# A change to a kernel

A Trainium2 kernel in Tile. Each change is traced through the code before it is run; then its result is given, and at the end why.

## The inputs

From the reference program:

~~~python
D_MODEL = 1024
BATCH = 1
SEQ = 512
DEPTH = 1
DEC_BATCH = 1
DEC_SEQ = 2048
PAST_LEN = 128
GRID_W = 64
D_MIX = D_MODEL
HEAD_DIM = 64
NA_HEADS = 4
NA_ROWS = 8
NA_COLS = 16
NA_WIDTH = NA_HEADS * HEAD_DIM
FN_GROUPS = 4
FN_GROUP_DIM = 64
FN_WIDTH = FN_GROUPS * FN_GROUP_DIM
MLA_HEADS = 4
MLA_Q_LORA = 256
MLA_KV_LORA = 128
MLA_NOPE = 64
MLA_ROPE = 32
MLA_V = 64
MLA_WIDTH = MLA_HEADS * MLA_V
MLA_Q_BLOCK = 128
ROPE_THETA = 10000.0
SGU_HEADS = 4
SGU_HEAD_DIM = 64
SGU_WIDTH = SGU_HEADS * SGU_HEAD_DIM
SGU_CHUNK = 128
D_IN = 3 * NA_WIDTH + FN_WIDTH + MLA_Q_LORA + MLA_KV_LORA + MLA_ROPE + 2 * SGU_WIDTH
D_FF = 2816
CONV_WIDTH = 3
ALPHA = (2 * DEPTH) ** 0.25
BETA = (8 * DEPTH) ** -0.25
LN_EPS = 1e-5
RMS_EPS = 1e-6
kernel_name = 'hymba_natten_fnet_mla_gmlp_encoder'
_drawn_inputs = setup_inputs
def setup_inputs(seed: int = 0) -> dict:
    key = jax.random.key(seed)
    ks = jax.random.split(key, 23)
    def nrm(k, shape, scale):
        return jax.random.normal(k, shape, jnp.float32) * scale
    L = DEPTH
    return {
        'x_prompt': nrm(ks[0], (BATCH, SEQ, D_MODEL), 1.0),
        'x_sample': nrm(ks[1], (DEC_BATCH, DEC_SEQ, D_MODEL), 1.0),
        'emb_ln_g': 1.0 + nrm(ks[2], (D_MODEL,), 0.05),
        'emb_ln_b': nrm(ks[3], (D_MODEL,), 0.02),
        'w_in': nrm(ks[4], (L, D_MODEL, D_IN), D_MODEL ** -0.5),
        'na_rpb': nrm(ks[5], (L, NA_HEADS, 2 * NA_ROWS - 1, 2 * NA_COLS - 1), 0.1),
        'mla_q_g': 1.0 + nrm(ks[6], (L, MLA_Q_LORA), 0.05),
        'w_uq': nrm(ks[7], (L, MLA_Q_LORA, MLA_HEADS, MLA_NOPE + MLA_ROPE), MLA_Q_LORA ** -0.5),
        'mla_kv_g': 1.0 + nrm(ks[8], (L, MLA_KV_LORA), 0.05),
        'w_ukv': nrm(ks[9], (L, MLA_KV_LORA, MLA_HEADS, MLA_NOPE + MLA_V), MLA_KV_LORA ** -0.5),
        'sgu_ln_g': 1.0 + nrm(ks[10], (L, SGU_WIDTH), 0.05),
        'sgu_ln_b': nrm(ks[11], (L, SGU_WIDTH), 0.02),
        'sgu_w': nrm(ks[12], (L, SGU_HEADS, SGU_CHUNK, SGU_CHUNK), SGU_CHUNK ** -0.5),
        'sgu_b': 1.0 + nrm(ks[13], (L, SGU_HEADS, SGU_CHUNK), 0.05),
        'w_out': nrm(ks[14], (L, D_MIX, D_MODEL), BETA * D_MIX ** -0.5),
        'ln1_g': 1.0 + nrm(ks[15], (L, D_MODEL), 0.05),
        'ln1_b': nrm(ks[16], (L, D_MODEL), 0.02),
        'w_up': nrm(ks[17], (L, D_MODEL, 2 * D_FF), D_MODEL ** -0.5),
        'conv_w': nrm(ks[18], (L, CONV_WIDTH, 2 * D_FF), 0.5),
        'conv_b': nrm(ks[19], (L, 2 * D_FF), 0.02),
        'w_down': nrm(ks[20], (L, D_FF, D_MODEL), BETA * D_FF ** -0.5),
        'ln2_g': 1.0 + nrm(ks[21], (L, D_MODEL), 0.05),
        'ln2_b': nrm(ks[22], (L, D_MODEL), 0.02),
    }
def setup_inputs(seed=0):
    import zlib
    import numpy as np
    out = dict(_drawn_inputs(seed))
    spreads = {}
    factors = {'emb_ln_b': 2.767,
     'na_rpb': 34.79,
     'mla_q_g': 8.0,
     'mla_kv_g': 8.0,
     'sgu_ln_g': 25.965,
     'sgu_ln_b': 45.545,
     'sgu_b': 18.979,
     'ln1_b': 2.792,
     'conv_b': 7.609,
     'ln2_b': 2.835}
    for name, (base, spread) in spreads.items():
        noise = np.random.default_rng([zlib.crc32(name.encode()), seed]).standard_normal(out[name].shape)
        drawn = base * np.exp(spread * noise) if base else spread * noise
        out[name] = __import__('jax').numpy.asarray(drawn.astype(out[name].dtype))
    for name, factor in factors.items():
        out[name] = (out[name] * factor).astype(out[name].dtype)
    return out
~~~

## The kernel

This version passes the check below. Parts that the changes do not touch are left out, as marked.

~~~python
import math
import numpy as np
import concourse.bass as bass
import concourse.tile as tile
from concourse import mybir
from concourse.masks import make_identity
F32 = mybir.dt.float32
F32R = mybir.dt.float32r
AF = mybir.ActivationFunctionType
ALU = mybir.AluOpType
AX = mybir.AxisListType
P = 128
D = 1024
KD = D // P
SEQS = ((0, 512), (1, 2048))
D_IN = 1952
D_FF = 2816
NF = D_FF // P
GRID_W = 64
ALPHA = 2.0 ** 0.25
LN_EPS = 1e-5
RMS_EPS = 1e-6
BIG = 1e30
RO = 5
RSZ = 800
NA_TYPES = {"A": (0, 384, 0), "B": (384, 512, -4), "C": (896, 384, -4), "P": (1280, 256, 0)}
NA_COLS = 1536
CW = (0, 8, 24, 32)
FF_BLOCKS = (((1, 0, 896),), ((1, 896, 896),), ((1, 1792, 256), (0, 0, 512)))
TOK0 = (2048, 0)
KEPT = (1, 2, 3, 5, 6)
XW = 900
HW = 450
def shape_constants():
# ... lines 35 to 39 left out
    c["rope_c"] = np.tile(np.concatenate([cos.T, cos.T], axis=0), (4, 1))
    c["rope_s"] = np.tile(np.concatenate([-sin.T, sin.T], axis=0), (4, 1))
    def cs(a, b, n):
        k = (a * b) % n
        th = 2.0 * np.pi * k.astype(np.float64) / n
        return np.cos(th), np.sin(th)
    i64, i128 = np.arange(64), np.arange(128)
    C, S = cs(i64[:, None], i64[None, :], 64)
# ... lines 48 to 52 left out
    C, S = cs(i128[:, None], i128[None, :], 128)
    c["dft1"] = np.concatenate([C, -S, S, C], axis=1)
    for s, T in SEQS:
        B = T // P
        CB = P // B
        p = np.arange(P)
        C, S = cs((p % B)[:, None], i128[None, :], T)
        c[f"tw{s}"] = np.concatenate([C, C, S, -S], axis=1)
        C, S = cs(np.arange(B)[:, None], np.arange(B)[None, :], B)
# ... lines 62 to 71 left out
        off, n, _ = NA_TYPES[t]
# ... lines 73 to 83 left out
def bcast(ap, n):
    return bass.AP(ap.tensor, ap.offset, [list(ap.ap[0]), [0, n]] + [list(x) for x in ap.ap[1:]])
def rows(ap, n=P):
    return bass.AP(ap.tensor, ap.offset, [[0, n]] + [list(x) for x in ap.ap])
class Builder:
    def __init__(self, tc, I, outs):
        self.tc, self.nc, self.I, self.outs = tc, tc.nc, I, outs
        self.uid = 0
    def t(self, pool, shape, tag, dt=F32, bufs=None):
        self.uid += 1
        kw = {} if bufs is None else {"bufs": bufs}
        return pool.tile(shape, dt, tag=tag, name=f"{tag}_{self.uid}", **kw)
    def load(self, out, in_):
        self.nc.sync.dma_start(out, in_)
    def store(self, out, in_):
        self.nc.sync.dma_start(out, in_)
    def hi(self, out, src, eng):
        nc = self.nc
        if eng == "act":
            nc.scalar.copy(out, src)
        elif eng == "dve":
            nc.vector.tensor_copy(out, src)
        else:
            nc.gpsimd.tensor_scalar(out, src, 1.0, 0.0, op0=ALU.mult, op1=ALU.add)
    def split(self, src, hi, lo, hi_eng="pool", lo_eng="pool"):
        nc = self.nc
        self.hi(hi, src, hi_eng)
        e = nc.gpsimd if lo_eng == "pool" else nc.vector
        e.tensor_tensor(lo, src, hi.bitcast(F32), op=ALU.subtract)
    def evac(self, ps, hi, lo):
        self.split(ps, hi, lo, "act", "dve")
    def mm3(self, ps, wh, wl, xh, xl, first, last):
        mm = self.nc.tensor.matmul
        mm(ps, wh, xh, start=first, stop=False)
        mm(ps, wh, xl, start=False, stop=False)
        mm(ps, wl, xh, start=False, stop=last)
    def rstd(self, small, out, var, eps, scale, tag):
        nc = self.nc
        s = self.t(small, list(out.shape), tag + "s")
        nc.scalar.activation(s, var, AF.Sqrt, bias=eps, scale=scale)
        nc.vector.reciprocal(out, s)
    def moments(self, small, x, tag):
        nc = self.nc
        st = self.t(small, [P, 2, 6], tag + "st")
        for i in range(2):
            nc.vector.bn_stats(st[:, i], x[:, i * 512:(i + 1) * 512])
        mv = self.t(small, [P, 2], tag + "mv")
        nc.vector.bn_aggr(mv, st)
        r = self.t(small, [P, 1], tag + "r")
        self.rstd(small, r, mv[:, 1:2], self.eps_ln, 1.0, tag)
        return mv[:, 0:1], r
    def normalize(self, small, x, tag):
        mu, r = self.moments(small, x, tag)
        self.nc.vector.tensor_scalar(x, x, mu, r, op0=ALU.subtract, op1=ALU.mult)
    def affine(self, x, g, b, eng="pool"):
        e = self.nc.gpsimd if eng == "pool" else self.nc.vector
        e.tensor_tensor(x, x, g, op=ALU.mult)
        e.tensor_tensor(x, x, b, op=ALU.add)
    def build(self):
        tc, nc, I = self.tc, self.nc, self.I
        with tc.tile_pool(name="cst", bufs=1, reuse_waits="tile") as cst, tc.tile_pool(name="scr", bufs=1, space=bass.MemoryType.DRAM) as scr:
# ... lines 145 to 150 left out
            def const(v, tag):
                a = self.t(cst, [P, 1], tag)
                nc.vector.memset(a, v)
                return a
# ... lines 155 to 178 left out
            with tc.tile_pool(name="arena", bufs=1, reuse_waits="tile") as self.A:
                self.phase1()
                psum = tc.tile_pool(name="p2p", bufs=1, space=bass.MemoryType.PSUM, reuse_waits="tile")
                self.pp = pp = psum.__enter__()
                mps = tc.tile_pool(name="mps", bufs=2, side="right", reuse_waits="tile")
                s1 = mps.__enter__()
                with tc.tile_pool(name="ffw", bufs=1, reuse_waits="tile") as w2, \
                        tc.tile_pool(name="ffs", bufs=2, reuse_waits="tile") as s2:
# ... lines 187 to 190 left out
                with tc.tile_pool(name="mls", bufs=2, reuse_waits="tile") as ms:
# ... lines 192 to 194 left out
                    wr = tc.tile_pool(name="wring", bufs=1, side="right", reuse_waits="tile")
                    self.wr = wr.__enter__()
                    self.wr2cm = tc.tile_pool(name="wring2", bufs=1, side="right", reuse_waits="tile")
# ... lines 198 to 208 left out
    def a(self, i, shape, dt=F32):
        return self.t(self.A, shape, f"a{i}", dt)
    def phase1(self):
        tc, nc, I = self.tc, self.nc, self.I
        w_in = I["w_in"][0].rearrange("(k p) n -> p k n", p=P)
        with tc.tile_pool(name="p1w", bufs=1, reuse_waits="tile") as wp, tc.tile_pool(name="p1x", bufs=1, reuse_waits="tile") as xp, \
                tc.tile_pool(name="p1s", bufs=2, reuse_waits="tile") as sp, \
                tc.tile_pool(name="p1p", bufs=1, space=bass.MemoryType.PSUM, reuse_waits="tile") as pp:
# ... lines 217 to 222 left out
            def load_w(i):
                f, c0, n = min(i, 13), max(i - 13, 0) * P, 32 if i == 15 else P
                s0 = src_off[i]
                raw = self.t(xp, [P, KD, P], "uv", bufs=2)
                self.load(raw[:, :, :n], w_in[:, :, s0:s0 + n])
                self.split(raw[:, :, :n], wh[f][:, :, c0:c0 + n], wl[f][:, :, c0:c0 + n], "act", "dve" if i > 4 and i % 2 else "pool")
# ... lines 229 to 232 left out
            def sgu_consts():
                self.load(sg, rows(I["sgu_ln_g"][0]))
                self.load(sb, rows(I["sgu_ln_b"][0]))
                for h in range(4):
                    self.load(bsb[64 * (h % 2):64 * (h % 2) + 64, h // 2], rows(I["sgu_b"][0, h], 64))
                wraw = self.t(xp, [P, 4, P], "uv", bufs=2)
                self.load(wraw, I["sgu_w"][0].rearrange("h p q -> p h q"))
                ps = self.t(pp, [P, 4, P], "tr", bufs=2)
                for h in range(4):
                    nc.tensor.transpose(ps[:, h], wraw[:, h], self.ident)
                nc.scalar.copy(wsT, ps)
            def bias_table():
                rt = self.t(xp, [4, RSZ // 32, 32], "uv", bufs=2)
                nc.vector.memset(rt, 0.0)
                self.load(rt[:, RO:RO + 15, 0:31], I["na_rpb"][0])
                nc.vector.tensor_scalar(rt, rt, -1.0, None, op0=ALU.mult)
                self.store(self.R, rt.rearrange("h a b -> h (a b)"))
            def conv_consts():
                raw = self.t(xp, [2 * NF, 4, P], "uv", bufs=2)
                for i in range(3):
                    self.load(raw[:, i], I["conv_w"][0, i].rearrange("(f p) -> f p", p=P))
                self.load(raw[:, 3], I["conv_b"][0].rearrange("(f p) -> f p", p=P))
                ps = self.t(pp, [P, 4, 2 * NF], "tr", bufs=2)
                for i in range(4):
                    nc.tensor.transpose(ps[:, i], raw[:, i], self.ident[:2 * NF, :2 * NF])
                nc.scalar.copy(self.cc, ps)
# ... lines 259 to 302 left out
            def turn(b):
                xh, xl = [], []
                for k in range(KD):
                    ps = self.t(pp, [P, 512], "tr", bufs=2)
                    for t in range(4):
                        nc.tensor.transpose(ps[:, t * P:(t + 1) * P], xs[b][t][:, k * P:(k + 1) * P], self.ident)
                    xh.append(self.t(xp, [P, 512], "xTh", F32R, bufs=9))
                    xl.append(self.t(xp, [P, 512], "xTl", F32R, bufs=9))
                    self.evac(ps, xh[k], xl[k])
                xT[b] = xh, xl
# ... lines 313 to 403 left out
        tc, nc, I, pp = self.tc, self.nc, self.I, self.pp
# ... lines 405 to 407 left out
        def scaled(raw, g, hi, lo):
            nc.gpsimd.tensor_scalar(hi, raw, g, 0.0, op0=ALU.mult, op1=ALU.add)
            nc.vector.scalar_tensor_tensor(lo, raw, g, hi.bitcast(F32), op0=ALU.mult, op1=ALU.subtract)
        uq = I["w_uq"][0].rearrange("(k p) h e -> p k h e", p=P)
        wraw = self.a(11, [P, 3, 512])
# ... lines 413 to 466 left out
                def qproj(m):
                    ps = self.t(pp, [P, 512], "s", bufs=3)
                    for k in range(2):
                        sl = slice(m * P, (m + 1) * P)
                        self.mm3(ps, uqh[:, k, sl], uql[:, k, sl], ch[:, k], cl[:, k], k == 0, k == 1)
                    return ps
# ... lines 473 to 522 left out
    def natten(self, nxt, before, small):
        with self.tc.tile_pool(name="naw", bufs=1, reuse_waits="tile") as wp, self.tc.tile_pool(name="nas", bufs=2, reuse_waits="tile") as sp:
            yield from self.natten_body(wp, sp, nxt, before, small)
    def natten_body(self, wp, sp, ahead, before, small):
        nc, I, pp = self.nc, self.I, self.pp
# ... lines 528 to 531 left out
        CFG = [dict(T=512, nr=8, types="P", ch0=(0,), lo=1280, n=256, ilo=(0, 0), nrep=(1, 1)),
# ... lines 533 to 536 left out
        def raw(s, j, i):
            if s == 0:
                if i == 0:
                    st["raw", j] = self.a((9, 6)[j], [P, 3, 512])
                a = st["raw", j][:, i]
                self.load(a, self.z[s][2 * i + j])
                return a
            a = self.a((3, 4)[cnt["raw"] % 2], [P, CFG[s]["T"]])
            cnt["raw"] += 1
            self.load(a, self.z[s][2 * i + j])
            return a
# ... lines 548 to 591 left out
        def table(s, j, c, hh):
            C = CFG[s]
# ... lines 594 to 610 left out
        def scores(u):
            s, j, c, hh, i = u
            C = CFG[s]
# ... lines 614 to 622 left out
            E = self.t(sp, [P, 512], "E", bufs=5)
# ... lines 624 to 632 left out
        def flip(u):
            s, j, c, hh, i = u
            C = CFG[s]
# ... lines 636 to 642 left out
            E = st.pop(("E", u))
# ... lines 644 to 650 left out
        def values(s, j, c, hh):
            C = CFG[s]
# ... lines 653 to 677 left out
        def turnover():
            st["cm"].__exit__(None, None, None)
            before.__exit__(None, None, None)
            st["cm"] = self.tc.tile_pool(name="nab", bufs=2, reuse_waits="tile")
            st["pool"] = st["cm"].__enter__()
            st["big"] = True
        st["cm"] = self.tc.tile_pool(name="nap", bufs=2, reuse_waits="tile")
        st["pool"], st["big"] = st["cm"].__enter__(), False
        LAG = 3
# ... lines 687 to 724 left out
    def fourier(self, wp, sp):
        tc, nc, I, pp = self.tc, self.nc, self.I, self.pp
        def table(name, n):
            raw = self.t(sp, [P, n], "A", bufs=2)
            self.load(raw, I[name])
            hi = self.t(wp, [P, n], "h_" + name, F32R)
            lo = self.t(wp, [P, n], "l_" + name, F32R)
            self.split(raw, hi, lo)
            return hi, lo
# ... lines 734 to 736 left out
        for s, T in SEQS:
            B = T // P
            CB = P // B
            tw = self.t(wp, [P, 512], "tw", bufs=2)
            self.load(tw, I[f"tw{s}"])
            for j in range(2):
# ... lines 743 to 763 left out
                for q4 in range(2 * nct // 4):
                    Yh = self.t(sp, [P, 4, 2, P], "Yh", F32R)
                    Yl = self.t(sp, [P, 4, 2, P], "Yl", F32R)
                    for q2 in range(2):
# ... lines 768 to 776 left out
                        A = self.t(sp, [P, 2, 2, P], "A", bufs=2)
# ... lines 778 to 797 left out
    def mla(self, sp):
        nc, pp = self.nc, self.pp
        QG = 256
        units = [(s, h, g, q) for s, T in SEQS[::-1] for h in range(4) for g in range(T // QG) for q in range(2)]
        K, V, Q, E, PT, PO = {}, {}, {}, {}, {}, {}
# ... lines 803 to 806 left out
        def slot(s, name, shape, dt):
            r = rings[s][name]
            i = r[cnt[name] % len(r)]
            cnt[name] += 1
            return self.a(i, shape, dt)
        def load_k(s, h, c):
            csl = slice(c * 512, c * 512 + 512)
            raw = self.t(sp, [P, 512], "raw", bufs=3)
            self.load(raw[0:64], self.K[s][h // 2, 64 * (h % 2):64 * (h % 2) + 64, csl])
            self.load(raw[64:96], self.Kr[s][:, csl])
            if c % 2 == 0:
                K[s, h] = K.get((s, h), []) + [slot(s, "K", [96, 2, min(2, nk(s)), 512], F32R)]
            k = K[s, h][c // 2][:, :, c % 2]
            self.split(raw[0:96], k[:, 0], k[:, 1], "act", "dve" if h == 0 else "pool")
            K[s, h, c] = k
        def load_v(s, h):
# ... lines 823 to 829 left out
            for c in range(n):
                raw = self.t(sp, [P, 4, 64], "raw", bufs=3)
                self.load(raw, self.V[s][c * 512:c * 512 + 512, 64 * h:64 * h + 64].rearrange("(t p) e -> p t e", p=P))
                t4 = slice(4 * c, 4 * c + 4)
                self.split(raw, v[:, t4, 0], v[:, t4, 1], "act", "pool")
            V[s, h] = v
        def load_q(s, h, g):
            gsl = slice(g * QG, g * QG + QG)
            raw = self.t(sp, [P, QG], "raw", bufs=3)
            self.load(raw[0:64], self.Q[s][h // 2, 64 * (h % 2):64 * (h % 2) + 64, gsl])
            self.load(raw[64:96], self.Q[s][2, 32 * h:32 * h + 32, gsl])
            q = self.t(sp, [96, 2, QG], "Q", F32R, bufs=3)
            self.split(raw[0:96], q[:, 0], q[:, 1])
            Q[s, h, g] = q
        def scores(u, c):
# ... lines 845 to 857 left out
        def softmax(u):
# ... lines 859 to 861 left out
            if nk(s) > 1:
                m = self.t(sp, [P, 1], "mm", bufs=6)
                nc.vector.tensor_reduce(m, E[u][1], axis=AX.X, op=ALU.max)
            nm = self.t(sp, [P, 1], "mnm", bufs=6)
# ... lines 866 to 871 left out
        def turn(u, c):
# ... lines 873 to 879 left out
            for k in range(4):
                kk = c * 4 + k
                nc.tensor.transpose(pt[:, k], e[:, kk * P:(kk + 1) * P], self.ident)
            if c == 0 and nk(s) > 1 and q == 0:
                pf = self.t(sp, [P, 4, P], "pf", bufs=1)
                nc.scalar.copy(pf, pt)
                self.split(pf, ph, pl)
            else:
                self.evac(pt, ph, pl)
        def values(grp, c):
            s, h, g = grp
            n = nk(s)
            if c == 0:
                PO[grp] = self.t(pp, [P, QG], "o", bufs=2)
            ph, pl = PT.pop((s, h, g, c))
            for k in range(4):
                v = V[s, h][:, 4 * c + k].rearrange("p a d -> p (a d)")
                nc.tensor.matmul(PO[grp], v, ph[:, k], start=c == 0 and k == 0, stop=False)
                nc.tensor.matmul(PO[grp], v, pl[:, k], start=False, stop=c == n - 1 and k == 3)
        def finish(grp):
            s, h, g = grp
            po = PO.pop(grp)
            hb = self.t(sp, [64, QG], "mhb", bufs=1)
            nc.scalar.copy(hb, po[64:128])
            o = self.t(sp, [64, QG], "om", bufs=1)
            nc.vector.tensor_tensor(o, po[0:64], hb, op=ALU.add)
            self.store(self.mix[s][512 + 64 * h:512 + 64 * h + 64, g * QG:g * QG + QG], o)
        lag = (5, 2)
        N = len(units)
        turns, outs = {}, {}
        for i, u in enumerate(units):
            y = i + lag[u[0]]
            turns.setdefault(y, []).append(u)
            if u[3] == 1:
                outs.setdefault(y + 1, []).append(u[:3])
        seen = set()
        def once(f, *a):
            if (f, a) not in seen:
                seen.add((f, a))
                f(*a)
# ... lines 920 to 924 left out
        for x in range(max(outs) + 1):
# ... lines 926 to 928 left out
            if a:
# ... lines 930 to 937 left out
                if (g, q) == (0, 1):
                    once(load_v, s, h)
                    n = (s, h + 1) if h < 3 else (s - 1, 0)
                    if n[0] >= 0:
                        for c in range(min(2, nk(n[0]))):
                            once(load_k, *n, c)
                if s == 1 and h == 2 and (g, q) == (0, 0):
                    self.load_wout()
            for c in range(4):
                if a and c < nk(a[0]):
                    scores(a, c)
                if b and c < nk(b[0]):
                    turn(b, c)
                if p and c < nk(p[0]):
                    values(p, c)
            if a:
# ... lines 954 to 957 left out
    def wtile(self):
        return self.t(self.wr, [P, KD, P], "w", F32R, bufs=12)
    def wraw(self, src):
        raw = self.t(self.wr, [P, KD, P], "wraw", bufs=2)
        self.load(raw, src)
        return raw
    def load_wout(self):
        H = D // 2
        self.W = {}
        wo = self.I["w_out"][0].rearrange("(k p) (a n) -> p k a n", p=P, a=KD)
        flat = lambda a: a.rearrange("p k n -> p (k n)")
        rest = self.halves((10, 12))
        for k in range(KD):
            raw = flat(self.wraw(wo[:, k]))
            for h in range(2):
                u = flat(self.wtile()) if k < 6 else next(rest)
                self.split(raw[:, h * H:(h + 1) * H], u[:, :H], u[:, H:], "act", "pool")
                self.W[k, h] = u
    def halves(self, slots):
        for i in slots:
            t = self.a(i, [P, 2, D], F32R)
            for h in range(2):
                yield t[:, h]
    def place(self, t):
        return (1, t) if t < 16 else (0, t - 16)
    def mix_ops(self, t):
        s, i = self.place(t)
        raw = self.wraw(self.mix[s].rearrange("(k p) t -> p k t", p=P)[:, :, i * P:(i + 1) * P])
        o = self.a((8, 9, 11)[t % 3], [P, 2, KD, P], F32R)
        for h in range(2):
            ks = slice(h * KD // 2, (h + 1) * KD // 2)
            self.split(raw[:, ks], o[:, 0, ks], o[:, 1, ks], "act", ("dve", "pool")[h])
        return o
    def outproj_head(self):
        self.G = {}
        for t in range(2):
            self.G[t] = self.mix_ops(t)
            yield
    def outproj(self, head):
        nc, I, pp, add = self.nc, self.I, self.pp, self.add
        H = D // 2
        with self.tc.tile_pool(name="p3", bufs=2, reuse_waits="tile") as sp:
            G, W, X, NT = self.G, self.W, {}, 20
            def fetch(t):
                s, i = self.place(t)
                X[t] = self.t(sp, [P, D], "x", bufs=3)
                self.load(X[t], self.y1[s][i * P:(i + 1) * P])
            def norm(t, x):
                s, i = self.place(t)
                mu, r = self.moments(sp, x, "ln1")
                nr = self.t(sp, [P, 1], "ln1n")
                nc.vector.tensor_scalar(nr, mu, r, -1.0, op0=ALU.mult, op1=ALU.mult)
                nc.scalar.activation(x, x, AF.Identity, bias=nr, scale=r)
                add("dve", x, x, g_bc, ALU.mult)
                add("pool", x, x, b_bc, ALU.add)
                self.store(self.x2[s][i * P:(i + 1) * P], x)
            def project(t):
                x, g = X.pop(t), G.pop(t)
                ps = [self.t(pp, [P, 512], tag, bufs=3) for tag in "st"]
                for h in range(2):
                    for k in range(KD):
                        u = W[k, h]
                        self.mm3(ps[h], g[:, 0, k], g[:, 1, k], u[:, :H], u[:, H:], k == 0, k == KD - 1)
                    a = x[:, h * H:(h + 1) * H]
                    nc.vector.scalar_tensor_tensor(a, a, ALPHA, ps[h], op0=ALU.mult, op1=ALU.add)
                norm(t, x)
            fetch(0)
            for t in range(NT):
                if t + 1 < NT:
                    fetch(t + 1)
                    if t + 1 not in G:
                        G[t + 1] = self.mix_ops(t + 1)
                if t == 0:
# ... lines 1031 to 1035 left out
    def ffn_up(self):
        tc, nc, I, pp = self.tc, self.nc, self.I, self.pp
        wup = I["w_up"][0].rearrange("(k p) n -> p k n", p=P)
        cw, cb = self.cc, self.cc[:, 3]
        KH = KD // 2
        names = ("B11", "T2", "T1", "T3", "B21", "T4", "B22")
        self.fhcm = tc.tile_pool(name="fh", bufs=1, side="right", reuse_waits="tile")
        fh = self.fhcm.__enter__()
        with tc.tile_pool(name="xo", bufs=1, reuse_waits="tile") as xo, tc.tile_pool(name="fu", bufs=1, reuse_waits="tile") as sp:
            X = {}
            def add(eng, out, a, b, op):
                (nc.gpsimd if eng == "pool" else nc.vector).tensor_tensor(out, a, b, op=op)
            def half(w):
                return (w // 2 + 1) // 2 * 2
            def operand(name, k, hw, src, lo_eng):
                self.split(src, X[name, 0][:, k, :hw], X[name, 1][:, k, :hw], "act", lo_eng)
            def operands(bi):
                segs = FF_BLOCKS[bi]
                w = sum(n + 2 for _, _, n in segs)
                hw = half(w)
                src = [None] * (2 * hw)
                c = 0
                for s, t0, n in segs:
                    for row in range(max(t0 - 1, 0), min(t0 + n + 1, SEQS[s][1])):
                        src[c + row - t0 + 1] = s, row
                    c += n + 2
                halves = []
                slot = 0
                for i in range(2):
                    cols = src[i * hw:(i + 1) * hw]
                    zeros = [c for c in range(hw) if cols[c] is None]
                    pieces, c = [], 0
                    while c < hw:
                        if cols[c] is None:
                            c += 1
                            continue
                        n = 1
                        while n < P and c + n < hw and cols[c + n] == (cols[c][0], cols[c][1] + n):
                            n += 1
                        pieces.append((slot, n, c) + cols[c])
                        slot += 1
                        c += n
                    halves.append((zeros, pieces))
                for name in names:
                    for i in range(2):
                        X[name, i] = self.t(xo, [P, KH, HW], f"{name}{i}", F32R)
                for k in range(KH):
                    xs = [self.t(self.wr2, [P, 8, P], "xs", bufs=2) for _ in range(2)]
                    for h, (_, pieces) in [(h, x) for h in range(2) for x in halves]:
                        i = 0
                        while i < len(pieces):
                            at, n, c, s, row = pieces[i]
                            x2 = self.x2[s].rearrange("t (h k e) -> t h k e", h=2, k=KH)[:, h, k]
                            m = 1
                            while n == P and i + m < len(pieces) and pieces[i + m][1] == P and pieces[i + m][3:] == (s, row + m * P):
                                m += 1
                            if m > 1:
                                self.load(xs[h][:, at:at + m], x2[row:row + m * P].rearrange("(t p) e -> p t e", p=P))
                            else:
                                self.load(xs[h][:n, at], x2[row:row + n])
                            i += m
                    def quarter(h, i, tag):
                        ps = self.t(pp, [P, 512], tag, bufs=3 if tag == "t" else 2)
                        zeros, pieces = halves[i]
                        for z in zeros:
                            nc.vector.memset(ps[:, z:z + 1], 0.0)
                        for at, n, c, _, _ in pieces:
                            nc.tensor.transpose(ps[:, c:c + n], xs[h][:n, at], self.ident[:n, :n])
                        return ps[:, :hw]
                    t = [self.t(sp, [P, HW], "u", bufs=5)[:, :hw] for _ in range(4)]
                    b11 = quarter(0, 0, "o")
                    operand("B11", k, hw, b11, "dve")
                    b12 = self.t(sp, [P, HW], "u", bufs=5)[:, :hw]
                    nc.scalar.copy(b12, quarter(0, 1, "o"))
                    add("dve", t[0], b12, b11, ALU.subtract)
                    b21 = quarter(1, 0, "t")
                    operand("B21", k, hw, b21, "dve")
                    b22 = quarter(1, 1, "t")
                    add("dve", t[1], b22, t[0], ALU.subtract)
                    add("dve", t[2], b22, b12, ALU.subtract)
                    add("dve", t[3], b21, t[1], ALU.subtract)
                    operand("T1", k, hw, t[0], "pool")
                    operand("T2", k, hw, t[1], "pool")
                    operand("T3", k, hw, t[2], "pool")
                    operand("T4", k, hw, t[3], "pool")
                    operand("B22", k, hw, b22, "dve")
                return segs, w, hw
            def weights(f):
                g = self.wraw(wup[:, :, f * P:f * P + P])
                v = self.t(self.wr2, [P, KD, P], "wraw2", bufs=2)
                self.load(v, wup[:, :, (NF + f) * P:(NF + f) * P + P])
                a11, a12, a21, a22 = g[:, :KH], g[:, KH:], v[:, :KH], v[:, KH:]
                s1, s2, s3, s4 = [self.t(self.wr2, [P, KH, P], "s", bufs=4) for _ in range(4)]
                add("pool", s1, a21, a22, ALU.add)
                add("dve", s2, s1, a11, ALU.subtract)
                add("pool", s3, a11, a21, ALU.subtract)
                add("dve", s4, a12, s2, ALU.subtract)
                out = []
                for i, x in enumerate((a11, s2, s1, s3, a12, a22, s4)):
                    u = self.wtile()
                    self.split(x, u[:, :KH], u[:, KH:], "act", "dve" if f < 2 and i % 2 == 0 else "pool")
                    if i in KEPT:
                        self.store(self.wu[f, KEPT.index(i)], u.bitcast(F32).rearrange("p k n -> p (k n)"))
                    out.append(u)
                return out
            def weights_again(f):
                g = self.wraw(wup[:, :, f * P:f * P + P])
                out = []
                for i in range(7):
                    u = self.wtile()
                    if i in KEPT:
                        self.load(u.bitcast(F32).rearrange("p k n -> p (k n)"), self.wu[f, KEPT.index(i)])
                    else:
                        h = slice(0, KH) if i == 0 else slice(KH, KD)
                        self.split(g[:, h], u[:, :KH], u[:, KH:], "act", "pool")
                    out.append(u)
                return out
            def product(ps, u, name, hw, first, last):
                xh, xl = X[name, 0], X[name, 1]
                mm = nc.tensor.matmul
                for k in range(KH):
                    a, b = u[:, k], u[:, KH + k]
                    mm(ps[:, :hw], a, xh[:, k, :hw], start=first and k == 0, stop=False, skip_group_check=True)
                    mm(ps[:, :hw], a, xl[:, k, :hw], start=False, stop=False, skip_group_check=True)
                    mm(ps[:, :hw], b, xh[:, k, :hw], start=False, stop=last and k == KH - 1, skip_group_check=True)
            def conv(hb, ft, n):
                c = self.t(fh, [P, XW], "h", bufs=5)
                nc.scalar.activation(c[:, :n], hb[:, 0:n], AF.Identity, bias=cb[:, ft:ft + 1], scale=cw[:, 0, ft:ft + 1])
                nc.vector.scalar_tensor_tensor(c[:, :n], hb[:, 1:n + 1], cw[:, 1, ft:ft + 1], c[:, :n], op0=ALU.mult, op1=ALU.add)
                nc.vector.scalar_tensor_tensor(c[:, :n], hb[:, 2:n + 2], cw[:, 2, ft:ft + 1], c[:, :n], op0=ALU.mult, op1=ALU.add)
                return c
            def features(bi, f, W):
                segs, w, hw = meta[bi]
                A11, S2, S1, S3, A12, A22, S4 = W
                bank = lambda tag: self.t(pp, [P, 512], tag, bufs=3)
                tmp = lambda: self.t(sp, [P, HW], "u", bufs=5)[:, :hw]
                x = bank("s")
                product(x, A11, "B11", hw, True, False)
                p1 = tmp()
                nc.scalar.copy(p1, x[:, :hw])
                y = bank("t")
                product(y, S2, "T2", hw, True, False)
                u2 = tmp()
                add("dve", u2, y[:, :hw], p1, ALU.add)
                z = bank("s")
                product(z, S1, "T1", hw, True, False)
                product(y, S3, "T3", hw, False, False)
                u3 = tmp()
                add("dve", u3, y[:, :hw], p1, ALU.add)
                product(x, A12, "B21", hw, False, True)
                hg = self.t(fh, [P, XW], "h", bufs=5)
                hv = self.t(fh, [P, XW], "h", bufs=5)
                nc.scalar.copy(hg[:, :hw], x[:, :hw])
                add("dve", hv[:, hw:2 * hw], z[:, :hw], u3, ALU.add)
                product(y, A22, "T4", hw, False, True)
                add("dve", hv[:, :hw], y[:, :hw], p1, ALU.add)
                product(z, S4, "B22", hw, False, True)
                add("dve", hg[:, hw:2 * hw], z[:, :hw], u2, ALU.add)
                n = w - 2
                c0, c1 = conv(hg, f, n), conv(hv, NF + f, n)
                nc.scalar.activation(c0[:, :n], c0[:, :n], AF.Gelu_apprx_tanh)
                nc.vector.tensor_tensor(c0[:, :n], c0[:, :n], c1[:, :n], op=ALU.mult)
                col = 0
                for s, t0, m in segs:
                    tok = t0 + TOK0[s]
                    self.store(self.g[f][:, tok:tok + m], c0[:, col:col + m])
                    col += m + 2
            meta = {}
            down_ops = self.down_ops()
            for bi in range(len(FF_BLOCKS)):
                meta[bi] = operands(bi)
                for f in range(NF):
                    W = weights_again(f) if bi else weights(f)
                    if bi:
                        next(down_ops, None)
                        next(down_ops, None)
                    if bi == len(FF_BLOCKS) - 1 and f == NF - 1:
                        self.down_head()
                    features(bi, f, W)
    def add(self, eng, out, a, b, op):
        (self.nc.gpsimd if eng == "pool" else self.nc.vector).tensor_tensor(out, a, b, op=op)
    def wdown(self, f):
        return self.I["w_down"][0].rearrange("(f p) (a n) -> p f a n", p=P, a=KD)[:, f]
    def gdown(self, h, k0, n, p):
        return self.g.rearrange("(h f) p t -> p h f t", h=2)[:, h, k0:k0 + n, 2 * p * P:2 * (p + 1) * P]
    def down_ops(self):
        add, H, FH = self.add, D // 2, NF // 2
        flat = lambda a: a.rearrange("p k n -> p (k n)")
        for k in range(FH):
            raw = []
            for h in range(2):
                raw.append(self.t(self.wr2, [P, KD, P], "wraw2", bufs=2))
                self.load(raw[h], self.wdown(h * FH + k))
            (b11, b12), (b21, b22) = [(flat(r)[:, :H], flat(r)[:, H:]) for r in raw]
            if k:
                t1, t2, t3, t4 = [self.t(self.wr2, [P, H], "s", bufs=4) for _ in range(4)]
                add("pool", t1, b12, b11, ALU.subtract)
                add("dve", t2, b22, t1, ALU.subtract)
                add("pool", t3, b22, b12, ALU.subtract)
                add("dve", t4, b21, t2, ALU.subtract)
            for i, x in enumerate((b11, t2, t1, t3, b21, t4, b22) if k else (b11, b12, b21, b22)):
                o = self.t(self.wr2, [P, D], "xs", F32R, bufs=2)
                self.split(x, o[:, :H], o[:, H:], "act", "pool")
                self.store(self.wd[k, i], o.bitcast(F32))
                yield
    def down_unit(self, unit, k, i):
        u = unit.rearrange("p k n -> p (k n)")
        self.load(u.bitcast(F32), self.wd[k, i])
        return u
    def plain_gate(self, p, raw, ops):
        for h in range(2):
            self.load(raw[:, h], self.gdown(h, 0, 1, p))
        for i in range(4):
            self.split(raw[:, i % 2, :, i // 2 * P:(i // 2 + 1) * P], ops[i][:, 0], ops[i][:, 1], "act", "dve")
    def down_fetch(self, p, pool, tag, bufs):
        x = [self.t(pool, [P, D], tag, bufs=bufs) for _ in range(2)]
        for i in range(2):
            s, t = (1, 2 * p + i) if p < 8 else (0, 2 * p + i - 16)
            self.load(x[i], self.x2[s][t * P:(t + 1) * P])
        return x
    def down_head(self):
        wr2 = self.wr2
        self.head_w = [self.down_unit(self.wtile(), 0, i) for i in range(4)]
        raw = self.t(wr2, [P, 2, 1, 2 * P], "wraw2", bufs=2)
        ops = self.t(wr2, [P, 4, 2, 1, P], "wraw2", F32R, bufs=2)
        self.head_g = [[ops[:, i] for i in range(4)]]
        self.plain_gate(0, raw, self.head_g[0])
        self.head_x = self.down_fetch(0, wr2, "xs", 2)
        raw = self.t(wr2, [P, 2, 1, 2 * P], "s", bufs=4)
        ops = [self.t(wr2, [P, 2, 2, 1, P], "s", F32R, bufs=4) for _ in range(2)]
        self.head_g.append([ops[i // 2][:, i % 2] for i in range(4)])
        self.plain_gate(1, raw, self.head_g[1])
    def ffn_down(self):
        nc, I, pp, add = self.nc, self.I, self.pp, self.add
        FH, H = NF // 2, D // 2
        NP = 5
        chunks = [(0,)] + [(k, k + 1) for k in range(1, FH, 2)]
        place = lambda i: (1, i) if i < 16 else (0, i - 16)
        with self.tc.tile_pool(name="fd", bufs=1, reuse_waits="tile") as sp:
            cnt = [4]
            def unit():
                cnt[0] += 1
                if (cnt[0] - 1) % 18 < 12:
                    return self.wtile()
                return self.t(sp, [P, KD, P], "wd", F32R, bufs=6)
            def gate(p, ks):
                n = len(ks)
                raw = self.t(sp, [P, 2, 2, 2 * P], "graw", bufs=2)[:, :, :n]
                for h in range(2):
# ... lines 1285 to 1294 left out
                for i, x in enumerate((a11, s2, s1, s3, a12, a22, s4) if n > 1 else (a11, a12, a21, a22)):
                    o = self.t(sp, [P, 2, 2, P], "go", F32R, bufs=14)[:, :, :n]
                    self.split(x, o[:, 0], o[:, 1], "act", "pool" if i % 2 else "dve")
                    out.append(o)
                return out
            def fetch(p):
                x = self.head_x if p == 0 else self.down_fetch(p, *((sp, "x", 2 * NP - 2) if p % NP else (self.wr2, "xs", 2)))
                return x
            def epilogue(t, x):
# ... lines 1304 to 1329 left out
            def bank(tag):
                return self.t(pp, [P, 512], tag, bufs=2 if tag == "o" else 3)
            def product(ps, G, W, first, last):
                for n, u in enumerate(W):
                    uh, ul = u[:, :H], u[:, H:]
                    mm = lambda a, b, st, sp_: nc.tensor.matmul(ps, a, b, start=st, stop=sp_, skip_group_check=True)
                    mm(G[:, 0, n], uh, first and n == 0, False)
                    mm(G[:, 0, n], ul, False, False)
                    mm(G[:, 1, n], uh, False, last and n == len(W) - 1)
            def gather(a, ps, init=False):
                if init:
                    nc.vector.scalar_tensor_tensor(a, a, ALPHA, ps, op0=ALU.mult, op1=ALU.add)
                else:
                    add("dve", a, a, ps, ALU.add)
            def plain(p, G, W, init, fin):
                for i in range(2):
                    for j in range(2):
                        ps = bank("st"[j])
                        for k in range(2):
                            product(ps, G[2 * i + k], [W[0, 2 * k + j]], k == 0, k == 1)
                            if i == 1:
                                yield
                        gather(xt[p][i][:, j * H:(j + 1) * H], ps, init)
                    if fin:
                        epilogue(2 * p + i, xt[p][i])
            def combine(p, G, W, ks, init, copy, adds, fin):
                x = xt[p]
                (x11, x12), (x21, x22) = [(a[:, :H], a[:, H:]) for a in x[:2]]
                X, Y, Z = bank("s"), bank("t"), bank("o")
                prod = lambda ps, i, first, last: product(ps, G[i], [W[k, i] for k in ks], first, last)
                prod(X, 0, True, False)
                if copy:
                    x.append(self.t(s2, [P, H], "xc", bufs=NP))
                    nc.scalar.copy(x[2], X)
                else:
# ... lines 1365 to 1390 left out
            NC = len(chunks)
# ... lines 1392 to 1399 left out
            def prepare(i):
                for k in chunks[i % NC]:
                    for j in range(7 if k else 4):
                        got[i, k, j] = self.down_unit(unit(), k, j)
                        yield
            G = dict(zip(jobs, self.head_g))
            xt = {}
            for n, (i, p) in enumerate(jobs):
                c = i % NC
                ks = chunks[c]
                if 0 < n < len(jobs) - 1:
                    i2, p2 = jobs[n + 1]
                    G[i2, p2] = gate(p2, chunks[i2 % NC])
                if i == start[p]:
                    xt[p] = fetch(p)
                if n == 0:
                    self.fhcm.__exit__(None, None, None)
                    s2cm = self.tc.tile_pool(name="fd2", bufs=1, reuse_waits="tile")
# ... lines 1418 to 1423 left out
                if n == 0 or jobs[n - 1][0] != i:
                    pending = prepare(i + 1) if i + 1 < steps else iter(())
                    for _ in range(18 - (7 * len(ks) if c else 4)):
                        next(pending, None)
                last = n + 1 == len(jobs) or jobs[n + 1][0] != i
                W = {(k, j): got[i, k, j] for k in ks for j in range(7 if c else 4)}
                init, fin = i == start[p], i == start[p] + NC - 1
# ... lines 1431 to 1435 left out
                for _ in run:
                    if last:
                        next(pending, None)
                if last:
                    for _ in pending:
                        pass
            s2cm.__exit__(None, None, None)
_INS = ['x_prompt', 'x_sample', 'emb_ln_g', 'emb_ln_b', 'w_in', 'na_rpb', 'mla_q_g', 'w_uq', 'mla_kv_g', 'w_ukv',
        'sgu_ln_g', 'sgu_ln_b', 'sgu_w', 'sgu_b', 'w_out', 'ln1_g', 'ln1_b', 'w_up', 'conv_w', 'conv_b', 'w_down',
        'ln2_g', 'ln2_b']
_OUTS = [((1, 512, 1024), 'float32'), ((1, 2048, 1024), 'float32')]
def kernel(**inputs):
# ... lines 1448 to 1450 left out
    arrays, I, outs = {}, {}, []
    host = {name: np.ascontiguousarray(inputs[name]) for name in _INS}
    host.update(shape_constants())
    for name, a in host.items():
        arrays[f"in_{name}_dram"] = a
        I[name] = nc.dram_tensor(f"in_{name}_dram", a.shape, mybir.dt.from_np(a.dtype), kind="ExternalInput").ap()
    for i, (shape, dtype) in enumerate(_OUTS):
        outs.append(nc.dram_tensor(f"out_{i}_dram", shape, mybir.dt.from_np(np.dtype(dtype)), kind="ExternalOutput").ap())
# ... lines 1459 to 1463 left out
~~~

## The check

Each version is built for the chip and then run in the instruction-level simulator with its race detector on. The run must end, and the outputs must be finite and agree with the reference within bounds. A version can fail by a data race, a semaphore race, a deadlock, NaN or inf, wrong values, a read of memory that it has not written, or a refusal by the build. The simulator fills memory that was never written with NaN and refuses most reads of bytes that still belong to an earlier tile. Tile gives a tile its slot at its first write; tiles of one tag take their slots in the order in which the code first writes them, while other ready work may be reordered; a deadlock over slots is found when the kernel is built.

## Change 1, to the kernel above

~~~diff
--- before.py
+++ after.py
@@ -1048,8 +1048,9 @@
             def half(w):
                 return (w // 2 + 1) // 2 * 2
             def operand(name, k, hw, src, lo_eng):
-                self.split(src, X[name, 0][:, k, :hw], X[name, 1][:, k, :hw], "act", lo_eng)
-            def operands(bi):
+                x = X[name, k]
+                self.split(src, x[:, 0, :hw], x[:, 1, :hw], "act", lo_eng)
+            def prefetch(bi):
                 segs = FF_BLOCKS[bi]
                 w = sum(n + 2 for _, _, n in segs)
                 hw = half(w)
@@ -1076,24 +1077,31 @@
                         slot += 1
                         c += n
                     halves.append((zeros, pieces))
-                for name in names:
-                    for i in range(2):
-                        X[name, i] = self.t(xo, [P, KH, HW], f"{name}{i}", F32R)
+                staged[bi] = halves, hw, []
+                meta[bi] = segs, w, hw
+            def rows_of(bi, k):
+                halves, hw, xs = staged[bi]
+                tiles = [self.t(self.wr2, [P, 8, P], ("xs", "wraw2")[k % 2], bufs=2) for _ in range(2)]
+                xs.append(tiles)
+                for h, (_, pieces) in [(h, x) for h in range(2) for x in halves]:
+                    i = 0
+                    while i < len(pieces):
+                        at, n, c, s, row = pieces[i]
+                        x2 = self.x2[s].rearrange("t (h k e) -> t h k e", h=2, k=KH)[:, h, k]
+                        m = 1
+                        while n == P and i + m < len(pieces) and pieces[i + m][1] == P and pieces[i + m][3:] == (s, row + m * P):
+                            m += 1
+                        if m > 1:
+                            self.load(tiles[h][:, at:at + m], x2[row:row + m * P].rearrange("(t p) e -> p t e", p=P))
+                        else:
+                            self.load(tiles[h][:n, at], x2[row:row + n])
+                        i += m
+            def operands(bi):
+                halves, hw, staging = staged[bi]
                 for k in range(KH):
-                    xs = [self.t(self.wr2, [P, 8, P], "xs", bufs=2) for _ in range(2)]
-                    for h, (_, pieces) in [(h, x) for h in range(2) for x in halves]:
-                        i = 0
-                        while i < len(pieces):
-                            at, n, c, s, row = pieces[i]
-                            x2 = self.x2[s].rearrange("t (h k e) -> t h k e", h=2, k=KH)[:, h, k]
-                            m = 1
-                            while n == P and i + m < len(pieces) and pieces[i + m][1] == P and pieces[i + m][3:] == (s, row + m * P):
-                                m += 1
-                            if m > 1:
-                                self.load(xs[h][:, at:at + m], x2[row:row + m * P].rearrange("(t p) e -> p t e", p=P))
-                            else:
-                                self.load(xs[h][:n, at], x2[row:row + n])
-                            i += m
+                    xs = staging[k]
+                    for name in names:
+                        X[name, k] = self.t(xo, [P, 2, HW], f"{name}{k}", F32R)
                     def quarter(h, i, tag):
                         ps = self.t(pp, [P, 512], tag, bufs=3 if tag == "t" else 2)
                         zeros, pieces = halves[i]
@@ -1119,7 +1127,8 @@
                     operand("T3", k, hw, t[2], "pool")
                     operand("T4", k, hw, t[3], "pool")
                     operand("B22", k, hw, b22, "dve")
-                return segs, w, hw
+                    if k + 2 < KH:
+                        rows_of(bi, k + 2)
             def weights(f):
                 g = self.wraw(wup[:, :, f * P:f * P + P])
                 v = self.t(self.wr2, [P, KD, P], "wraw2", bufs=2)
@@ -1151,13 +1160,13 @@
                     out.append(u)
                 return out
             def product(ps, u, name, hw, first, last):
-                xh, xl = X[name, 0], X[name, 1]
                 mm = nc.tensor.matmul
                 for k in range(KH):
+                    xh, xl = X[name, k][:, 0, :hw], X[name, k][:, 1, :hw]
                     a, b = u[:, k], u[:, KH + k]
-                    mm(ps[:, :hw], a, xh[:, k, :hw], start=first and k == 0, stop=False, skip_group_check=True)
-                    mm(ps[:, :hw], a, xl[:, k, :hw], start=False, stop=False, skip_group_check=True)
-                    mm(ps[:, :hw], b, xh[:, k, :hw], start=False, stop=last and k == KH - 1, skip_group_check=True)
+                    mm(ps[:, :hw], a, xh, start=first and k == 0, stop=False, skip_group_check=True)
+                    mm(ps[:, :hw], a, xl, start=False, stop=False, skip_group_check=True)
+                    mm(ps[:, :hw], b, xh, start=False, stop=last and k == KH - 1, skip_group_check=True)
             def conv(hb, ft, n):
                 c = self.t(fh, [P, XW], "h", bufs=5)
                 nc.scalar.activation(c[:, :n], hb[:, 0:n], AF.Identity, bias=cb[:, ft:ft + 1], scale=cw[:, 0, ft:ft + 1])
@@ -1200,17 +1209,28 @@
                     tok = t0 + TOK0[s]
                     self.store(self.g[f][:, tok:tok + m], c0[:, col:col + m])
                     col += m + 2
-            meta = {}
+            meta, staged = {}, {}
             down_ops = self.down_ops()
+            prefetch(0)
+            rows_of(0, 0)
             for bi in range(len(FF_BLOCKS)):
-                meta[bi] = operands(bi)
+                ahead = weights_again(0) if bi else weights(0)
+                if bi == 0:
+                    rows_of(0, 1)
+                operands(bi)
+                last = bi == len(FF_BLOCKS) - 1
                 for f in range(NF):
-                    W = weights_again(f) if bi else weights(f)
-                    if bi:
-                        next(down_ops, None)
-                        next(down_ops, None)
-                    if bi == len(FF_BLOCKS) - 1 and f == NF - 1:
-                        self.down_head()
+                    W = ahead if f == 0 else weights_again(f) if bi else weights(f)
+                    if bi and f < NF - 1:
+                        for _ in range(3 if f % 2 else 2):
+                            next(down_ops, None)
+                    if f == NF - 1:
+                        if last:
+                            self.down_head()
+                        else:
+                            prefetch(bi + 1)
+                            rows_of(bi + 1, 0)
+                            rows_of(bi + 1, 1)
                     features(bi, f, W)
     def add(self, eng, out, a, b, op):
         (self.nc.gpsimd if eng == "pool" else self.nc.vector).tensor_tensor(out, a, b, op=op)
~~~

### Trace

1. The hunks, in order.
 - `operand`: X becomes one tile per (name, k), with hi in plane 0 and lo in plane 1.
 - `prefetch(bi)`: computes the pieces and fills `staged` and `meta`; no tile is made.
 - `rows_of(bi, k)`: makes two [P, 8, P] tiles of pool `self.wr2`, tag `xs` for even k and `wraw2` for odd k, both bufs=2, and loads x2 rows into them.
 - `operands`: takes `staging[k]`, makes `X[name, k]` as [P, 2, HW], and ends k = 0 and k = 1 with `rows_of(bi, k + 2)`.
 - `product`: reads the new X layout.
 - Driver: `weights`/`weights_again` for f = 0 moves ahead of `operands`. `down_ops` is advanced 2 or 3 times for f < 21. At f = 21 of blocks 0 and 1 the next block's rows for k = 0 and 1 are loaded.

2. X layout. `operand` writes `x[:, 0, :hw]` and `x[:, 1, :hw]`; `product` reads the same planes as `xh` and `xl` for k = 0..3. All seven names are in `names` and are written in each k. The dtype stays F32R, and the innermost run is contiguous. Every byte read has been written under the same key, so this closes.

3. X space. Before: 14 tiles of 4·450·4 = 7200 bytes, 100800 in all. After: 28 tiles of 2·450·4 = 3600 bytes, also 100800, plus at most 16 bytes of padding per tile (448). The growth is small. The new `wraw2` tiles are [P, 8, P], 4096 bytes, equal to the existing `[P, KD, P]`.

4. Pieces per block.
 - Block 0: w = 898, hw = 450. Column 0 and columns 898, 899 are None. Half 0 has 128·3 + 65, half 1 has 128·3 + 64: 8 slots.
 - Block 1: rows 895..1792. Half 0 has 128·3 + 66 and half 1 has 128·3 + 64: 8 slots.
 - Block 2: w = 772, hw = 386. Half 0 is 128, 128, 1, then 127 after two None columns; half 1 is 128, 128, 128, 1: 8 slots.
 Each slot index is at most 7, within the tile's 8. Each `quarter` transposes only `xs[h][:n, at]`, the same slices that were loaded. No unwritten read.

5. Block 0 start. `rows_of(0, 0)` takes both `xs` slots. `weights(0)` takes one `wraw2` tile `v`, four `s` tiles and seven `w` tiles. `rows_of(0, 1)` then takes two `wraw2` tiles. Is `v` still held? Its readers are the adds and the splits of `a21`-derived and `a22` parts, all issued inside `weights(0)`, and their `wtile` outputs need 7 of 12 slots. So `v` is released with nothing later needed. In `operands(0)`, k = 0 reads `xs`, then `rows_of(0, 2)` reuses `xs`; k = 1 reads `wraw2`, then `rows_of(0, 3)` reuses it. This start closes.

6. Block 0, f = 21. `weights(21)` makes its `v` and finishes reading it; `rows_of(1, 0)` and `rows_of(1, 1)` follow. `down_ops` has not been started at this point, because `if bi and f < NF - 1` is false for bi = 0. Both tags are free to turn over. Next, `weights_again(0)` asks for seven `w` tiles while seven belong to f = 21. Those are read by `features(0, 21)`, which is earlier in the code. It needs no tile from the new rows, so no cycle forms.

7. Block 1 and the generator. `down_ops` is now advanced for f = 0..20: the eleven even f give 22 and the ten odd f give 30, a total of 52 yields. Each k of the generator yields `4` times for k = 0 and `7` times after that, one per `self.store(self.wd[k, i], ...)`. 52 − 4 = 48 = 6·7 + 6. Thus k = 1..6 are complete, and k = 7 has done i = 0..5 and is suspended before i = 6.

8. What does the suspended k = 7 still hold? The list is `(b11, t2, t1, t3, b21, t4, b22)`, so i = 6 is `b22`, which is `flat(raw[1])[:, H:]`. `raw[1]` was made with tag `wraw2`, bufs=2. Its last reader, `self.split(x, o[:, :H], o[:, H:], "act", "pool")` for i = 6, comes only with the first `next(down_ops, None)` of block 2, after `operands(2)`. `raw[0]` holds b11 and b12. Its readers (the t1 and t3 adds and the i = 0 split) are all issued, so that slot is free.

9. At f = 21 of block 1, `last` is false, so `rows_of(2, 0)` takes the two `xs` slots and `rows_of(2, 1)` asks for two `wraw2` slots. Its h = 0 tile gets the slot of `raw[0]`. Its h = 1 tile finds the other slot still held by `raw[1]`, which the i = 6 split frees.

10. Could the scheduler bring the i = 6 split forward? It writes `o = self.t(self.wr2, [P, D], "xs", F32R, bufs=2)`. Within tag `xs` the order of first writes is: the two tiles of `rows_of(2, 0)`, the two of `rows_of(2, 2)` (issued at the end of k = 0 in `operands(2)`), then `o`. With two slots, `o` can be written only after at least one of the `rows_of(2, 2)` tiles is released.
 - The first `rows_of(2, 2)` tile, h = 0, is read by `quarter(0, ...)` of k = 2, with PSUM tag `o`, bufs=2.
 - The second, h = 1, is read by `quarter(1, ...)` of k = 2, with PSUM tag `t`.
 Is h = 0 alone enough to free a slot early? `quarter(0, ...)` of k = 2 feeds `operand("B11", ...)`, `b12` and t[0]. The k = 2 temporaries are five `u` tiles from a bufs=5 tag, created after those of k = 1. In k = 1 the tiles `t[1]`, `t[2]` and `t[3]` are first written from `b22` and `b21`, which come from `xs[1]`, the blocked h = 1 tile.

11. Refining step 10: what exactly must precede the k = 2 `quarter(0, 1)`? Reading the h = 0 tile to the end needs both `quarter(0, 0)` and `quarter(0, 1)` of k = 2, each with a PSUM bank of tag `o`. The two k = 1 banks of that tag are `b11` and the one copied into `b12`. `b11` is released after the B11 split and `add("dve", t[0], b12, b11, ...)`; the other bank by `nc.scalar.copy(b12, ...)`. In k = 1 these need only the h = 0 rows. The `u` slots in k = 1 are taken at first write: b12, t[0], then the blocked t[1]. So both k = 1 `o` banks can come free, and the k = 2 transposes of h = 0 are not excluded by tags alone. Whether they pass the blocked `quarter(1, ...)` of k = 1 depends on reordering on one engine.

12. Does that escape hold? Even if the h = 0 tile of `rows_of(2, 2)` is loaded and fully transposed early, `rows_of(2, 2)` also has its h = 1 tile, whose first write precedes `o`. That tile takes the second `xs` slot after `rows_of(2, 0)` h = 1 is read by k = 0. Then `o` could take the h = 0 slot, provided the engines really emit the k = 2 transposes, the i = 6 copy and the Pool subtract before the stalled k = 1 work. On Pool, `self.split` for i = 6 sits after the k = 1..3 Pool splits of T1..T4, of which T2, T3 and T4 in k = 1 depend on the blocked rows. The load and store queues, the `u` tag and the `w` tag of `weights_again` lie between as well. Code order therefore has a plain circle: `rows_of(2, 1)` h = 1 → i = 6 split → `xs` slot → k = 2 transposes → k = 1 transposes → `rows_of(2, 1)` h = 1. Only a deep reordering across a stalled phase would break it.

13. Is such a held reader harmless in the passing version by the same count? There block 1 gives 44 yields: 4 + 5·7 + 5, suspended in k = 6 with `raw[1]` held. But its `operands(2)` took only `xs` tiles, so no `wraw2` slot was asked for while `raw[1]` was held. The new request is what closes the circle.

14. Remaining places. Block 2 would need 74 − 52 = 22 yields and has room for 52, so all `wd` pieces would be stored before `down_head` reads `self.wd[0, i]`. `weights_again` reads `self.wu`, stored in block 0. No fault is found in these.

15. Weighing. Data placement, shapes and space hold. The turnover from block 1 to block 2 asks for a second `wraw2` slot that a suspended `down_ops` still owns, and its releasing split is queued behind the very rows that wait. The forecast is a slot deadlock, found when the kernel is built.

Verdict before the run: it deadlocks (chance of passing: 5 in 100).

### Result

The version passed the check. It also gave the right result on a Trainium2 chip.

## Why change 1 passed

A near version deadlocked:

~~~text
DeadlockException: Deadlock detected!
Tile xs_3792_18773 (needed by I-18778, InstDMACopy from kernel.py::97) is waiting for a slot of tag 'xs' of pool 'wring2' (bufs=2); all of that tag's slots are held by xs_3741_18532, xs_3791_18772.
Tile wraw_3857_19079 (needed by I-19080, InstDMACopy from kernel.py::97) is waiting for a slot of tag 'wraw' of pool 'wring' (bufs=2); all of that tag's slots are held by wraw_3744_18551, wraw_3767_18699.
Tile wraw2_3745_18553 (needed by I-18554, InstDMACopy from kernel.py::97) is waiting for a slot of tag 'wraw2' of pool 'wring2' (bufs=2); all of that tag's slots are held by wraw2_3742_18541, wraw2_3743_18542.
[cut]
~~~

From that version to this one:

~~~diff
--- before.py
+++ after.py
@@ -1080,6 +1080,4 @@
                 staged[bi] = halves, hw, []
                 meta[bi] = segs, w, hw
-                for k in range(2):
-                    rows_of(bi, k)
             def rows_of(bi, k):
                 halves, hw, xs = staged[bi]
@@ -1215,17 +1213,23 @@
             down_ops = self.down_ops()
             prefetch(0)
+            rows_of(0, 0)
             for bi in range(len(FF_BLOCKS)):
                 ahead = weights_again(0) if bi else weights(0)
+                if bi == 0:
+                    rows_of(0, 1)
                 operands(bi)
                 last = bi == len(FF_BLOCKS) - 1
                 for f in range(NF):
-                    if f == NF - 1 and not last:
-                        prefetch(bi + 1)
                     W = ahead if f == 0 else weights_again(f) if bi else weights(f)
                     if bi and f < NF - 1:
                         for _ in range(3 if f % 2 else 2):
                             next(down_ops, None)
-                    if last and f == NF - 1:
-                        self.down_head()
+                    if f == NF - 1:
+                        if last:
+                            self.down_head()
+                        else:
+                            prefetch(bi + 1)
+                            rows_of(bi + 1, 0)
+                            rows_of(bi + 1, 1)
                     features(bi, f, W)
     def add(self, eng, out, a, b, op):
~~~

Tile refuses a build when tag slots form a circle. At f = 21 of block 0, `weights(21)` needs a `wraw2` slot for `v`. Here `W = ...` comes before `rows_of(bi + 1, 1)`, so `v` takes its slot first.

The near version called `prefetch(bi + 1)`, which then ran both `rows_of` calls, before that line. Its message fits: `wraw2_3742` and `wraw2_3743` are the rows of block 1, k = 1, and `wraw2_3745` is `v`, just after `wraw_3744`. Without `v`, `features(0, 21)` cannot finish reading the bufs=1 X tiles. `operands(1)` cannot replace them, and the `t` banks stay in tag order behind `features`. So `xs_3741` is likely kept by untransposed k = 0 rows while `xs_3792` waits.

The turn into block 2 is tighter: `raw[1]` of down_ops k = 7 awaits its i = 6 split. That split needs only `o`, the next `xs` tile after `rows_of(2, 2)`. The k = 2 half-0 rows are released by transposes into two `o` banks, which need no k = 1 half-1 row. Likely the scheduler issues them early. The code's tag orders allow this, the stated reordering permits it, and the build accepted it.

The trace in hindsight. The forecast was wrong. Step 12 went wrong, after step 11 had found the way out. It said "Only a deep reordering across a stalled phase would break it" and took Pool's code order as binding, although between these splits only data needs and first writes within one tag keep code order, and other ready work may move.

The printed lines decide: the `xs` tile is freed by `nc.tensor.transpose(ps[:, c:c + n], xs[h][:n, at], ...)` alone. The k = 2 copy into `b12` does queue in tag `u` behind the blocked `t[1]`, but that copy is not needed to free the rows. Two `o` banks hold both quarters, so `o` for i = 6 gets a slot and `raw[1]` is released. The circle drawn in step 12, step 13's claim that the new request closes it, and step 15's that the releasing split is queued behind the waiting rows, are false; the counts of 52 and 44 yields are right.

Step 6 reached the right result and stated that the row loads follow `weights(21)`, but did not say that the build depends on that order.

To carry over. When staging tiles are prefetched from a shared tag, follow each held slot to the reads that free it, and call a circle only if same-tag first-write order, data needs or another order that Tile keeps close it, not code order across ready work. Check that the current stage's last request for that tag comes before the prefetch.
